# A change to a kernel

A Trainium2 kernel in raw Bass. Each change is traced through the code before it is run; then its result is given, and at the end why.

## The inputs

From the reference program:

~~~python
D_MODEL = 1024
BATCH = 1
SEQ = 256
DEPTH = 1
CHUNK = 64
D_MIX = D_MODEL
CONV_WIDTH = D_MIX // 2
CONV_GROUPS = 8
CONV_K = 3
HGRN_WIDTH = D_MIX - CONV_WIDTH
HGRN_HEADS = 4
HGRN_DK = HGRN_WIDTH // HGRN_HEADS
HGRN_DV = HGRN_WIDTH // HGRN_HEADS
N_PROJ_SLOTS = 7
PROJ_WIDTH = 3 * CONV_WIDTH + 4 * HGRN_WIDTH
MEM_LEN = 256
XATTN_HEADS = 4
XATTN_HEAD_DIM = D_MODEL // XATTN_HEADS
N_GROUPS = 4
EXPERTS_PER_GROUP = 4
N_EXPERTS = N_GROUPS * EXPERTS_PER_GROUP
TOPK_IN_GROUP = 2
D_EXPERT = D_MODEL // 2
EPS = 1e-6
D_RNN = 1344
LRU_BLOCKS = 4
LRU_BLOCK_W = D_RNN // LRU_BLOCKS
CONV_W = 4
LRU_C = 8.0
N_HEADS = 16
HEAD_DIM = 64
N_KV_GROUPS = 4
HEADS_PER_GROUP = N_HEADS // N_KV_GROUPS
CMP_BLOCK = 32
CMP_STRIDE = 16
SEL_BLOCK = 64
N_SELECT = 16
WINDOW = 512
PHI_HIDDEN = 256
Q_BLOCK = 32
SEL_FORCED = 1e4
NEG_INF = -1e30
REL_BUCKETS = 32
REL_MAX_DIST = 128
D_FF = 4 * D_MODEL
NORM_EPS = 1e-6
Q_W = N_HEADS * HEAD_DIM
KV_W = N_KV_GROUPS * HEAD_DIM
def setup_inputs(seed=0):
    out = dict(first_inputs(seed))
    for name, value in second_inputs(seed + 1).items():
        if name != "x":
            out[name + "_2"] = value
    return out
def setup_inputs(seed=0):
    import zlib
    import numpy as np
    out = dict(_drawn_inputs(seed))
    spreads = {}
    factors = {'hgrn_norm': 3.069,
     'xattn_norm': 8.0,
     'mem_norm': 8.0,
     'b_group': 59.445,
     'b_expert': 24.98,
     'gate_a_b_2': 8.0,
     'gate_x_b_2': 5.295,
     'phi_k_pe_2': 8.0,
     'phi_v_pe_2': 3.624,
     'q_norm_2': 8.0,
     'kc_norm_2': 8.0,
     'ks_norm_2': 8.0,
     'kw_norm_2': 8.0,
     'ffn_norm': 5.204}
    for name, (base, spread) in spreads.items():
        noise = np.random.default_rng([zlib.crc32(name.encode()), seed]).standard_normal(out[name].shape)
        drawn = base * np.exp(spread * noise) if base else spread * noise
        out[name] = __import__('jax').numpy.asarray(drawn.astype(out[name].dtype))
    for name, factor in factors.items():
        out[name] = (out[name] * factor).astype(out[name].dtype)
    return out
~~~

## The kernel

This version passes the check below. Parts that the changes do not touch are left out, as marked.

~~~python
from contextlib import ExitStack
import numpy as np
import concourse.bass as bass
from concourse import mybir
F32 = mybir.dt.float32
F32R = mybir.dt.float32r
ALU = mybir.AluOpType
ACT = mybir.ActivationFunctionType
AX = mybir.AxisListType
EPS = 1e-6
SLOT = 2048
RING = 4
# ... lines 13 to 23 left out
    def add(name, js, parts=128, n=2048):
# ... lines 25 to 27 left out
        add(t, range(2 if t in ("hf", "hq", "hi", "hg", "cc", "cx", "cb") else 4))
# ... lines 29 to 85 left out
n_sq n_rs n_dg n_ev n_mu n_hi n_lo sw_hi sw sv_d sv_a sp ev_a ev_d x_add xf x4
hi_eo hg_f hg_k hg_ln hg_b hg_eb hg_kd0 hg_kd1 hg_kd hg_qe kdt hs_d hs_e hs_k hs_q hs_sm
ya_h ya hs_s os_q os_v os_r os_s os_o yb0 yb_h yb
xs_mx xs_e xs_p xt_a xt_d xo_c xo_h xo hh_h hh r_lg r_bi cmb oh pa og xn xn_h xn_l xg pt ht_h ht_l ht_p y_h y_l bi_t bc_z bl_h bl gn_c gn hr_q hr_r hr_v hr qn
# ... lines 90 to 92 left out
ACT_READS = ([("hf", 0), ("hf", 1), ("hq", 0), ("hq", 1), ("hi", 0), ("hi", 1)] + [("k", j) for j in range(4)]
             + [("v", j) for j in range(4)] + [("hg", 0), ("hg", 1), ("cc", 0), ("cc", 1)] + [("q", j) for j in range(4)]
             + [("silu", x_) for x_ in range(EXPERTS)] + [(t, i) for t in ("ksvs", "kwvw", "q2a", "q2b") for i in range(2)]
             + [("ug", 0), ("ug", 1), ("w1", 0), ("w1", 1)] + [("ug", j) for j in range(2, 6)]
             + [(t, j) for t in ("ga", "gb") for j in range(4)] + [(t, j) for t, j in RNN if t == "ur"] + [("min", j) for j in range(16)])
DVE_READS = ([("cx", 0), ("cx", 1), ("cb", 0), ("cb", 1)] + [("hid", x_) for x_ in range(EXPERTS)] + [("kcvc", 0), ("kcvc", 1)])
# ... lines 99 to 104 stand in the diff
             ("ur", 5), ("step", 0, 2), ("step", 1, 0), ("conv", 5), ("lru", 2), ("step", 0, 3), ("step", 1, 1), ("step", 0, 4), ("gates", 2),
             ("pb", 0), ("step", 1, 2), ("step", 2, 0), ("pbe", 0), ("lru", 3), ("step", 1, 3), ("step", 2, 1), ("step", 1, 4), ("gates", 3),
             ("pb", 1), ("step", 2, 2), ("step", 3, 0), ("pbe", 1), ("pb", 2), ("step", 2, 3), ("step", 3, 1), ("pbe", 2),
             ("pb", 3), ("step", 2, 4), ("step", 3, 2), ("pbe", 3), ("step", 3, 3), ("step", 3, 4),
             ("pa", 0), ("pa", 1), ("pae", 0), ("pa", 2), ("pa", 3), ("pae", 1), ("pa", 4), ("pa", 5), ("pae", 2), ("pa", 6), ("pa", 7), ("pae", 3)]
def build(nc, x, mem, cst, sml, bcon, fng, moe, weights, table, out):
    plan = unit_plan()
    at = {key: n for n, (key, _, _) in enumerate(plan)}
# ... lines 113 to 116 left out
    slots, before = [], []
    extra = range(at["up", 0], at["down", 2 * EXPERTS - 1] + 1)
    last = {}
    for n in range(len(plan)):
        allowed = range(RING + 2) if n in extra else range(RING)
        slot = min(allowed, key=lambda a: (last.get(a, -1), a))
        slots.append(slot)
        before.append(last.get(slot))
        last[slot] = n
    lows = {}
    for n, (key, _, _) in enumerate(plan):
# ... lines 128 to 132 left out
    with ExitStack() as ctx:
# ... lines 134 to 160 left out
        banks = [ctx.enter_context(nc.psum_tensor(f"bank{i}", [128, 512], F32)) for i in range(8)]
        def C(name):
            return Ct[:, c_at[name][0]:c_at[name][1]]
        def S(name):
            return St[:, s_at[name][0]:s_at[name][1]]
# ... lines 166 to 182 left out
        HF, HQ, KK, B_, EB, QE, KD = (room(1024).rearrange("p (h t) -> p h t", h=4) for _ in range(7))
        V_, VE, VO, KDT = (room(1024).rearrange("p (i f) -> p i f", i=2) for _ in range(4))
# ... lines 185 to 187 left out
        MEMX = room(2048).rearrange("p (i f) -> p i f", i=2)
        E_ = [room(1024) for _ in range(3)]
        ORH = room2(1024).re("p (h t) -> p h t", h=4)
# ... lines 191 to 193 left out
        SG = MEMX[:, 1, :].rearrange("p (h t) -> p h t", h=4)
        YA, OR, YAH = (at_word(area0 + a, 1024).re("p (h t) -> p h t", h=4) for a in (4096, 4096 + 2048, 4096 + 3072))
        SR = [E_[2][:, 0:512], E_[2][:, 512:1024], MEMX[:, 0, 0:512], MEMX[:, 0, 512:1024]]
        SR = [r.rearrange("p (h v) -> p h v", h=4) for r in SR]
        SM = [E_[hp][:, 0:512].rearrange("p (a t) -> p a t", t=128) for hp in range(2)]
        O2, RS = HQ, KD
# ... lines 200 to 263 left out
        BL = [BLP[:, 960 * p:960 * p + 960].re("p (i g c) -> p i g c", i=16, g=4) for p in range(2)]
# ... lines 265 to 293 left out
        cw2 = S("cw2")[0:112, :].rearrange("p (j c) -> p j c", j=4)
        cb2 = S("cb2")[0:112, :]
# ... lines 296 to 303 left out
        TURNS = [(0, X, S("g_mix"), XT, XH, False), (1, MEMX, S("g_mem"), MT, MTH, False), (2, X, S("g_xa"), XT, XH, False),
                 (3, X, S("g_ffn"), XT, XH, False), (4, X, gain2, XR, XRH, True), (4, X, gain2, XT, XH, False),
                 (5, X, S("g_mlp"), XT, XH, False)]
        SUMS = [0, 4, 8, 12, 16, 24]
        SCALES = [0, 2, 4, 6, 8, 12]
        bank_at, full = {}, {}
# ... lines 310 to 315 left out
                return spare[slots[n] - RING][0:parts, 0:w]
            return ring[0:parts, slots[n] * SLOT:slots[n] * SLOT + w]
        def head(h):
# ... lines 319 to 324 stand in the diff
        @block.tensor
        def _(e):
            rotation = [list(range(8)), 0]
            freed = {}
            done = Chain(s["pe_done"])
            begun, ended = set(), set()
            def let_go():
                begun.difference_update(ended)
                ended.clear()
            def take(key):
                order = [b for b in rotation[0]]
                while order[rotation[1] % len(order)] in begun:
                    rotation[1] += 1
                b = order[rotation[1] % len(order)]
                rotation[1] += 1
                bank_at[key] = b
                if b in freed:
                    e.wait_ge(s[freed[b][0]], freed[b][1])
                return b
# ... lines 344 to 347 left out
            def turn(q, a):
                _, src, _, _, _, back = TURNS[q]
                i, hf = a // 2, a % 2
                b = take(("turn", q, a))
                for j in range(4):
                    m = e.matmul(banks[b][:, j * 128:(j + 1) * 128], src[:, i, (4 * hf + j) * 128:(4 * hf + j + 1) * 128],
# ... lines 354 to 435 left out
            for j, c in ((1, 0), (1, 1)):
                proj_t("hf", j, c, 8, 128, XTT, "ev_a")
            for j in range(2):
                for c in range(2):
                    proj_t("hq", j, c, 8, 128, XTT, "ev_a")
# ... lines 441 to 448 left out
            def fill_kv(f):
                if f == 0:
                    wait_turn(1)
                if f < len(FILL_KV):
                    name, j, c = FILL_KV[f]
                    if name == "k":
                        proj_t("k", j, c, 8, 128, (MT, MTH), "ev_a")
# ... lines 456 to 459 left out
            for i in range(2):
                b = take(("kdt", i))
                e.wait_ge(s["hg_kd"], 1)
                for h in range(4):
# ... lines 464 to 531 stand in the diff
                e.wait_ge(s["x_add"], a + 1)
                turn(2, a)
            scale_row(2)
            for j in range(4):
                for c in range(2):
                    proj_t("q", j, c, 8, 128, XTT, "ev_a", turned=2 if (j, c) == (0, 0) else None)
            e.wait_ge(s["ev_a"], READ_AT["q", 3])
            for h in range(4):
                b = take(("xs", h))
# ... lines 541 to 544 left out
                full["xs", h] = done(m)
                freed[b] = ("xs_e", h + 1)
            for h in range(4):
                b = take(("xt", h))
# ... lines 549 to 552 left out
                full["xt", h] = done(m)
                freed[b] = ("xt_d" if h % 2 else "xt_a", h // 2 + 1)
            for h in range(4):
                b = take(("xo", h))
# ... lines 557 to 616 left out
            def turn_hidden(x_):
                b = take(("th", x_))
                e.wait_ge(s["ev_d"], READ_AT["hid", x_])
# ... lines 620 to 695 left out
            def dense_lhs(k, i):
                if k % 2 == 0 and i == 0:
                    e.wait_ge(s["hh"], k // 2 + 1)
# ... lines 699 to 765 left out
            e.wait_ge(s["ev_a"], READ_AT["w1", 1])
# ... lines 767 to 994 left out
        def _(e):
            own = Chain(s["c_act"])
            reads = [0]
            def read_out(key, instruction):
                reads[0] += 1
                assert READ_AT[key] == reads[0], key
                instruction.then_inc(s["ev_a"], 1)
            def high(n):
                if n < len(plan):
# ... lines 1004 to 1006 left out
                    e.activation(high_of(n).r, slot_of(n).f, ACT.Copy).then_inc(s["w_hi"], 1)
# ... lines 1008 to 1016 left out
            def turn_high(q):
                _, _, _, dst, dst_high, _ = TURNS[q]
                for p in range(4):
                    e.wait_ge(s["n_mu"], 4 * q + p + 1)
                    e.activation(dst_high[pair(p)].r, dst[pair(p)].f, ACT.Copy).then_inc(s["n_hi"], 1)
# ... lines 1022 to 1037 left out
            e.activation(SH.r, WS.f, ACT.Copy).then_inc(s["sw_hi"], 1)
# ... lines 1039 to 1069 left out
            def fill_kv(f):
                if 1 <= f <= len(FILL_KV):
# ... lines 1072 to 1074 left out
                    if name == "v" and j % 2 == 1:
# ... lines 1076 to 1079 left out
                        read_out(("v", j - 1 + c), e.activation(VM[:, c, (j // 2) * 512:(j // 2 + 1) * 512],
                                                                banks[bank_at["v", j - 1, c]][:, :], ACT.Copy))
# ... lines 1082 to 1085 left out
            for i in range(2):
                e.wait_ge(s["pe_done"], full["kdt", i])
                e.activation(KDT[:, i, :], banks[bank_at["kdt", i]][:, :], ACT.Copy).then_inc(s["kdt"], 1)
            for r in range(16):
                ev = E_[r % 3][:, 0:64 * (16 - r)].rearrange("p (a t) -> p a t", a=64)
                e.wait_ge(s["hs_d"], r + 1)
                e.activation(ev, ev, ACT.Exp).then_inc(s["hs_e"], 1)
                fill_kv(2 + r)
            def fill_mix(f):
                if f >= 1:
                    name, j, c = FILL_MIX[f - 1]
                    if c == 1 and name == "hg":
                        wait_unit((name, j))
                        read_out((name, j), e.activation(SG[pair(j)], banks[bank_at[name, j]][:, :].rearrange("p (j t) -> p j t", j=2), ACT.Silu))
                    if c == 1 and name == "cc":
                        copy_out((name, j), CC[pair(j)])
                    if c == 1 and name == "cb":
                        e.wait_ge(s["ev_d"], READ_AT["cb", j])
# ... lines 1104 to 1123 stand in the diff
            e.dma_start(MOE, moe).then_inc(s["l_g"], 16)
            for a in range(4):
                e.wait_ge(s["x_add"], a + 1)
                square(2, X, a)
# ... lines 1128 to 1138 left out
            for h in (0, 2):
                e.wait_ge(s["pe_done"], full["xt", h])
                e.activation(PT[:, :, h, :], banks[bank_at["xt", h]][:, :].rearrange("p (m t) -> p m t", m=2), ACT.Copy).then_inc(s["xt_a"], 1)
            for h in range(4):
                e.wait_ge(s["pe_done"], full["xo", h])
                e.activation(OT[pair(h)].f, banks[bank_at["xo", h]][:, :].rearrange("p (c t) -> p c t", c=2), ACT.Copy).then_inc(s["xo_c"], 1)
                e.wait_ge(s["xo_c"], h + 1)
                e.activation(OTH[pair(h)].r, OT[pair(h)].f, ACT.Copy).then_inc(s["xo_h"], 1)
# ... lines 1147 to 1154 left out
            e.activation(LGT[0:20, :], banks[bank_at["rl"]][0:20, 0:256], ACT.Copy).then_inc(s["r_lg"], 1)
            ahead(("gate", 0))
            e.wait_ge(s["xn"], 1)
            e.activation(XMH.r, XM.f, ACT.Copy).then_inc(s["xn_h"], 1)
# ... lines 1159 to 1169 left out
            for a in range(2):
                e.wait_ge(*((s["ht_p"], 1) if a == 0 else (s["ev_d"], READ_AT["hid", 0])))
                e.activation(HI[pair(a)].r, HH[pair(a)].f, ACT.Copy).then_inc(s["hh_h"], 1)
            def gathered(g):
                for c in range(2):
                    for half, dst in enumerate((XGH, XG)):
                        e.wait_ge(s["pe_done"], full["xg", g, c, half])
                        if g >= 2:
                            e.wait_ge(s["w_used"], at["up", 2 * last_of(g - 2) + 1] + 1)
                        e.activation(dst[g % 2].r[:, 4 * c:4 * c + 4, :], banks[bank_at["xg", g, c, half]][:, :].rearrange("p (c s) -> p c s", c=4),
                                     ACT.Copy).then_inc(s["xg"], 1)
            def hidden_high(x_):
# ... lines 1182 to 1184 left out
                e.activation(HTH[x_ % 2].r, banks[bank_at["th", x_]][:, :].rearrange("p (c s) -> p c s", c=4), ACT.Copy).then_inc(s["ht_h"], 1)
            def outcome_high(g):
# ... lines 1187 to 1189 left out
                for h in range(2):
                    e.activation(YEH.r[:, h, :], banks[bank_at["dn", g, h]][:, :], ACT.Copy).then_inc(s["y_h"], 1)
# ... lines 1192 to 1194 left out
            for x_ in range(1, EXPERTS):
# ... lines 1196 to 1201 left out
                if x_ >= 3:
                    e.wait_ge(s["ev_d"], READ_AT["hid", x_ - 2])
# ... lines 1204 to 1224 left out
            def block_high(p):
                e.wait_ge(s["ev_d"], READ_AT["kcvc", p])
                e.activation(BLH[:, 960 * p:960 * p + 960].r, BLP[:, 960 * p:960 * p + 960].f, ACT.Copy).then_inc(s["bl_h"], 1)
# ... lines 1228 to 1256 left out
            e.activation(GNT[0:48, :], banks[bank_at["gn"]][0:48, 0:256], ACT.Copy).then_inc(s["gn_c"], 1)
            e.wait_ge(s["ev_a"], READ_AT["q2b", 1])
            for i in range(2):
                if i == 1:
                    e.wait_ge(s["hr_r"], 1)
                e.activation(sqv[:, 0:1536], QK[:, i * 1536:(i + 1) * 1536], ACT.Square).then_inc(s["hr_q"], 1)
            e.wait_ge(s["hr_v"], 1)
            e.activation(hr, hr, ACT.Sqrt).then_inc(s["hr"], 1)
# ... lines 1265 to 1284 left out
            e.activation(KCN[0:15, :, 0, :], banks[b][0:15, 0:256].rearrange("p (g d) -> p g d", g=4), ACT.Copy).then_inc(s["kc_v"], 1)
            ahead(("ug", 3))
            gelu_out(3)
            for sg in range(4):
                e.wait_ge(s["pe_done"], full["kt", sg])
                e.activation(KT[:, sg // 2, 2 * (sg % 2):2 * (sg % 2) + 2, :], banks[bank_at["kt", sg]][:, :].rearrange("p (j t) -> p j t", j=2),
                             ACT.Copy, scale=S("kn")[:, sg // 2:sg // 2 + 1]).then_inc(s["kt"], 1)
# ... lines 1292 to 1297 left out
            for gh in range(2):
                e.wait_ge(s["pe_done"], full["pct", gh])
                e.activation(PCT[:, 2 * gh:2 * gh + 2, :], banks[bank_at["pct", gh]][:, :].rearrange("p (j t) -> p j t", j=2), ACT.Copy).then_inc(s["pct"], 1)
            def turned_p(g):
# ... lines 1302 to 1304 left out
                e.activation(PTb[g % 4][:, 0:256], banks[bank_at["at0", g // 2]][:, 256 * (g % 2):256 * (g % 2) + 256], ACT.Copy).then_inc(s["at_ta"], 1)
                e.wait_ge(s["pe_done"], full["at1", g])
                e.activation(PTb[g % 4][:, 256:768], banks[bank_at["at1", g]][:, :], ACT.Copy).then_inc(s["at_ta"], 1)
            for p in range(10):
# ... lines 1309 to 1327 left out
                if p >= 2:
                    e.wait_ge(s["pe_done"], full["ao", 2 * p - 3])
                    e.activation(YB.f[:, p - 2, :], banks[bank_at["ao", p - 2]][:, 256:512], ACT.Copy).then_inc(s["at_y"], 1)
            def lru_step(bk, step):
# ... lines 1332 to 1354 left out
                if step == 2:
                    e.wait_ge(s["lr_m"], bk + 1)
                    e.activation(M, M, ACT.Sqrt, scale=-1.0).then_inc(s["lr_sq"], 1)
                if step == 4:
                    xc = slice(3 * bk, 3 * bk + 3)
                    e.wait_ge(s["lr_gy"], bk + 1)
                    e.activation(GEH[:, xc, :].r, GE[:, xc, :].f, ACT.Copy).then_inc(s["gy_h"], 1)
            for what, *a in RNN_ORDER:
# ... lines 1363 to 1365 left out
                elif what == "conv":
# ... lines 1367 to 1378 left out
                    e.activation(XCH[pair(j)].r, XC[pair(j)].f, ACT.Copy).then_inc(s["xc_h"], 1)
                elif what == "ybs":
                    e.wait_ge(s["at_y"], 2 * j + 2)
                    e.activation(YBH[pair(j)].r, YB[pair(j)].f, ACT.Copy).then_inc(s["yb2_h"], 1)
                elif what == "step":
                    lru_step(*a)
                elif what == "pae":
                    e.wait_ge(s["mg2d"], j + 1)
                    e.activation(GAH[pair(j)].r, GA[pair(j)].f, ACT.Copy).then_inc(s["mg_h"], 1)
# ... lines 1388 to 1393 left out
            def relu_out(j, u):
# ... lines 1395 to 1400 left out
                e.activation(ZH[j % 3][pair(u)].r, Z[j % 3][pair(u)].f, ACT.Copy).then_inc(s["z_h"], 1)
# ... lines 1402 to 1416 left out
        def _(e):
            own = Chain(s["c_dve"])
            reads = [0]
            def after(k):
                e.wait_ge(s["c_dve"], k)
# ... lines 1422 to 1433 left out
            def low_of(value, value_high):
                return e.tensor_tensor(value.r, value.f, value_high.r.bitcast(F32), ALU.subtract)
            def spread_gain(q, a):
# ... lines 1437 to 1439 left out
                e.tensor_tensor(dst[tile_cut(hf, 1 - i if back else i)].f, banks[bank_at["turn", q, a]][:, :].rearrange("p (j t) -> p j t", j=4),
                                gain_of[:, 4 * hf:4 * hf + 4].unsqueeze(2).to_broadcast([128, 4, 128]), ALU.mult).then_inc(s["n_ev"], 1)
            def diagonal(q, i):
# ... lines 1443 to 1445 left out
                e.tensor_scalar(dg[2 * (q % 2) + i], C("rev") if back else ident, rows[r][k][5], None, ALU.mult).then_inc(s["n_dg"], 1)
# ... lines 1447 to 1452 left out
            def turn_low(q, p):
                _, _, _, dst, dst_high, _ = TURNS[q]
                e.wait_ge(s["n_hi"], 4 * q + p + 1)
                low_of(dst[pair(p)], dst_high[pair(p)]).then_inc(s["n_lo"], 1)
# ... lines 1457 to 1505 left out
            low_of(WS, SH).then_inc(s["sw"], 1)
# ... lines 1507 to 1523 left out
            e.wait_ge(s["ev_a"], READ_AT["hf", 1])
# ... lines 1525 to 1543 left out
            for i in range(2):
                e.wait_ge(s["ev_a"], READ_AT["hi", i])
                e.tensor_scalar(VE[:, i, :], V_[:, i, :], C("par")[:, 0:1], None, ALU.mult)
                e.tensor_scalar(VO[:, i, :], V_[:, i, :], C("par")[:, 1:2], None, ALU.mult).then_inc(s["hi_eo"], 1)
            normalise(1)
            e.wait_ge(s["hg_b"], 1)
            e.tensor_tensor(kd16, b16[:, :, 15:16].to_broadcast([128, 64, 16]), b16, ALU.subtract).then_inc(s["hg_kd0"], 1)
# ... lines 1551 to 1555 left out
            for r in range(16):
                n = 16 - r
                ev = E_[r % 3][:, 0:64 * n].rearrange("p (a t) -> p a t", a=64)
                if r >= 3:
                    e.wait_ge(s["pe_done"], full["sc", r - 3])
                e.tensor_tensor(ev, b16[:, :, r:16], b16[:, :, r:r + 1].to_broadcast([128, 64, n]), ALU.subtract).then_inc(s["hs_d"], 1)
                e.wait_ge(s["hs_e"], r + 1)
# ... lines 1563 to 1577 stand in the diff
                        read_out((name, p), e.tensor_tensor(U[:, 2 * p:2 * p + 2, 2:258], banks[bank_at[name, p]][:, :].rearrange("p (j t) -> p j t", j=2),
                                                            CC[pair(p)], ALU.mult))
                        e.wait_ge(s["ev_d"], READ_AT["cx", p])
                        after(k_pad)
                        for h in (2 * p, 2 * p + 1):
                            after(own(e.tensor_scalar(CV[:, h, :], U[:, h, 0:256], cw[:, h:h + 1], None, ALU.mult)))
                            after(own(e.scalar_tensor_tensor(out=CV[:, h, :], in0=U[:, h, 1:257], scalar=cw[:, 4 + h:5 + h], in1=CV[:, h, :],
                                                             op0=ALU.mult, op1=ALU.add)))
                            after(own(e.scalar_tensor_tensor(out=CV[:, h, :], in0=U[:, h, 2:258], scalar=cw[:, 8 + h:9 + h], in1=CV[:, h, :],
                                                             op0=ALU.mult, op1=ALU.add)))
                    if c == 1 and name == "cb":
                        wait_unit((name, p))
                        read_out((name, p), e.tensor_tensor(YA.f[pair(p)], banks[bank_at[name, p]][:, :].rearrange("p (j t) -> p j t", j=2),
                                                            CV[pair(p)], ALU.mult))
                        e.wait_ge(s["ya_h"], p + 1)
# ... lines 1593 to 1598 stand in the diff
                e.wait_ge(s["pe_done"], full["ds", j - 1])
                if j == 1:
                    e.tensor_copy(dst, banks[b][:, :].rearrange("p (h v) -> p h v", h=4)).then_inc(s["hs_s"], 1)
                else:
                    if j >= 5:
                        e.wait_ge(s["pe_done"], full["o", j - 4])
                    e.wait_ge(s["hg_eb"], 1)
                    e.wait_ge(s["hs_s"], j - 1)
                    for h in range(4):
# ... lines 1608 to 1635 stand in the diff
            for j in range(4):
                ahead(("q", j))
            for h in range(4):
                a = slice(2 * h, 2 * h + 2)
# ... lines 1640 to 1643 left out
                after(own(e.reciprocal(xri[:, a], xsm[:, a])))
# ... lines 1645 to 1650 left out
            for h in range(4):
                e.wait_ge(s["xo_h"], h + 1)
                low_of(OT[pair(h)], OTH[pair(h)]).then_inc(s["xo"], 1)
# ... lines 1654 to 1656 left out
            def b4(a):
                return a.unsqueeze(2).to_broadcast([128, 2, 4])
            def first_of(dst, n, src, most):
                eq, c = hits[:, n], hits[:, 3 + n]
                after(own(e.tensor_reduce(most, src, AX.X, ALU.max)))
                after(own(e.tensor_tensor(eq[:, :, 1:5], src, b4(most), ALU.is_equal)))
                after(own(e.tensor_tensor_scan(c.rearrange("p i n -> p (i n)"), seg, eq.rearrange("p i n -> p (i n)"), 0.0, ALU.mult, ALU.max)))
                return e.tensor_tensor(dst, c[:, :, 1:5], c[:, :, 0:4], ALU.subtract)
            def route_group():
                e.wait_ge(s["pe_done"], full["rt"])
                e.tensor_tensor(LG, banks[bank_at["rt"]][:, 0:40].rearrange("p (i n) -> p i n", i=2),
                                S("br").unsqueeze(1).to_broadcast([128, 2, 20]), ALU.add).then_inc(s["r_bi"], 1)
# ... lines 1669 to 1721 left out
            def hidden(x_):
                wait_unit(("up", 2 * x_ + 1))
                e.wait_ge(s["ev_a"], READ_AT["silu", x_])
# ... lines 1725 to 1742 left out
                    e.tensor_tensor(xs, banks[bank_at["add", 3 + g, a]][:, :], xs, ALU.add).then_inc(s["x_add"], 1)
# ... lines 1744 to 1753 left out
            low_of(XM, XMH).then_inc(s["xn_l"], 1)
# ... lines 1755 to 1759 left out
            e.wait_ge(s["ev_a"], READ_AT["silu", 0])
# ... lines 1761 to 1766 left out
            for a in range(2):
                e.wait_ge(s["hh_h"], a + 1)
                low_of(HH[pair(a)], HI[pair(a)]).then_inc(s["hh"], 1)
# ... lines 1770 to 1812 left out
            def blocks(p):
                wait_unit(("kcvc", p))
                o = banks[bank_at["kcvc", p]][:, :].rearrange("p (j t) -> p j t", j=2)
                for g in range(4):
                    for par in range(2):
                        lo, hi = 64 * (g % 2), 64 * par
                        src, dst = o[lo:lo + 64, g // 2, :], BL[p].f[hi:hi + 64, :, g, :]
# ... lines 1820 to 1825 left out
                low_of(BLP[:, 960 * p:960 * p + 960], BLH[:, 960 * p:960 * p + 960]).then_inc(s["bl"], 1)
# ... lines 1827 to 1848 left out
            e.reciprocal(hr, hs).then_inc(s["hr_v"], 1)
# ... lines 1850 to 1867 left out
            e.tensor_scalar(cs, cs, 1.0 / 64, EPS, ALU.mult, ALU.add).then_inc(s["kc_m"], 1)
            e.wait_ge(s["kc_p"], 1)
            e.tensor_tensor(KCN[0:15, :, 1, :], kr, cs.unsqueeze(2).to_broadcast([15, 4, 64]), ALU.mult)
            e.tensor_tensor(KCN[0:15, :, 2, :], kr, cs.unsqueeze(2).to_broadcast([15, 4, 64]), ALU.mult).then_inc(s["kc_n"], 1)
# ... lines 1872 to 1877 left out
            e.tensor_scalar(KCT.rearrange("p g c -> p (g c)"), banks[bank_at["kct"]][:, 0:60], S("kcn"), None, ALU.mult).then_inc(s["kct"], 1)
# ... lines 1879 to 1889 left out
            e.tensor_tensor(cf, cf, cm.unsqueeze(2).to_broadcast([128, 32, 15]), ALU.subtract).then_inc(s["cs_m"], 1)
# ... lines 1891 to 1909 left out
            for p in range(8):
                for h in (2 * p, 2 * p + 1):
# ... lines 1912 to 1915 left out
                    e.tensor_tensor(P0, banks[bank_at["as0", h]][:, 0:256].rearrange("p (s n) -> p s n", s=2),
                                    BI0[:, h, :].unsqueeze(1).to_broadcast([128, 2, 128]), ALU.add).then_inc(s["at_ev"], 1)
                    e.wait_ge(s["pe_done"], full["as1", h])
                    e.tensor_tensor(P1, banks[bank_at["as1", h]][:, :].rearrange("p (s n) -> p s n", s=2),
                                    BI1[:, h, :].unsqueeze(1).to_broadcast([128, 2, 256]), ALU.add).then_inc(s["at_ev"], 1)
# ... lines 1921 to 1931 left out
            def lru_step(bk, step):
# ... lines 1933 to 1943 left out
                if step == 4:
                    xc = slice(3 * bk, 3 * bk + 3)
                    e.wait_ge(s["gy_h"], bk + 1)
                    low_of(GE[:, xc, :], GEH[:, xc, :]).then_inc(s["gy"], 1)
            for what, *a in RNN_ORDER:
# ... lines 1949 to 1951 left out
                elif what == "conv":
                    e.wait_ge(s["ev_a"], READ_AT["ur", j])
# ... lines 1954 to 1962 left out
                    low_of(XC[pair(j)], XCH[pair(j)]).then_inc(s["xc"], 1)
                elif what == "ybs":
                    e.wait_ge(s["yb2_h"], j + 1)
                    low_of(YB[pair(j)], YBH[pair(j)]).then_inc(s["yb2"], 1)
                elif what == "step":
                    lru_step(*a)
                elif what == "pbe":
                    wait_unit(("pb", j))
                    e.wait_ge(s["ev_a"], READ_AT["gb", j])
                    e.scalar_tensor_tensor(out=GB[pair(j)], in0=GB[pair(j)], scalar=1.0, in1=banks[bank_at["pb", j]][:, :].rearrange("p (c t) -> p c t", c=2),
                                           op0=ALU.add, op1=ALU.mult).then_inc(s["gb_o"], 1)
                elif what == "pae":
                    wait_unit(("pa", 2 * j + 1))
                    e.wait_ge(s["ev_a"], READ_AT["ga", j])
# ... lines 1977 to 1979 left out
                    low_of(GA[pair(j)], GAH[pair(j)]).then_inc(s["mg"], 1)
# ... lines 1981 to 1983 left out
            def squared(j, u):
                e.wait_ge(s["ev_a"], READ_AT["min", 2 * j + u])
# ... lines 1986 to 1988 left out
                low_of(zz, ZH[j % 3][pair(u)]).then_inc(s["z"], 1)
# ... lines 1990 to 2009 left out
        def _(e):
# ... lines 2011 to 2015 left out
            half = C("nh")[:, 0:1]
            def scales(r):
                for i in range(2):
# ... lines 2019 to 2025 left out
                    e.tensor_tensor(t[5], t[5], half, ALU.pow).then_inc(s["n_rs"], 1)
            def scales_of_two(r):
                for i in range(2):
# ... lines 2029 to 2041 left out
                    e.tensor_tensor(t[5], t[5], half, ALU.pow).then_inc(s["n_rs"], 1)
                for i in range(2):
                    e.tensor_tensor(rows[r][i][4], rows[r][i][4], half, ALU.pow).then_inc(s["n_rs"], 1)
# ... lines 2045 to 2051 left out
            e.wait_ge(s["ev_a"], READ_AT["hq", 1])
            e.tensor_tensor(QE, EB, HQ, ALU.mult).then_inc(s["hg_qe"], 1)
            for r in range(16):
                ev = E_[r % 3][:, 0:64 * (16 - r)].rearrange("p (a t) -> p a t", a=64)
                e.wait_ge(s["hs_k"], r + 1)
                e.tensor_tensor(ev, ev, q16[:, :, r:16], ALU.mult).then_inc(s["hs_q"], 1)
# ... lines 2058 to 2063 left out
            e.tensor_tensor(cs, cs, C("nh")[0:15, 0:4], ALU.pow).then_inc(s["kc_p"], 1)
# ... lines 2065 to 2109 left out
        def _(e):
            e.dma_start(X[:, 1, :], x[:, 1, :]).then_inc(s["l_x1"], 16)
            e.dma_start(Ct[:, 0:CST_FIRST], cst[:, 0:CST_FIRST]).then_inc(s["l_c"], 16)
            for n, (key, parts, w) in enumerate(plan):
# ... lines 2114 to 2122 left out
                if name in ("gate", "up", "down") and j >= 32:
# ... lines 2124 to 2128 left out
                    src = weights[bass.ds(start, parts * w)].rearrange("(p f) -> p f", p=parts)
                else:
                    src = weights[offset_of[key]:offset_of[key] + parts * w].rearrange("(p f) -> p f", p=parts)
                e.dma_start(slot_of(n).f, src).then_inc(s[f"w{slots[n]}"], 16)
# ... lines 2133 to 2162 left out
    I = {k: _np.asarray(v) for k, v in inputs.items()}
# ... lines 2164 to 2260 left out
~~~

## The check

Each version is built for the chip and then run in the instruction-level simulator with its race detector on. The run must end, and the outputs must be finite and agree with the reference within bounds. A version can fail by a data race, a semaphore race, a deadlock, NaN or inf, wrong values, a read of memory that it has not written, or a refusal by the build. The simulator fills memory that was never written with NaN and refuses most reads of bytes that still belong to an earlier tile.

## Change 1, to the kernel above

~~~diff
--- before.py
+++ after.py
@@ -99,6 +99,7 @@
 READ_AT = {key: n + 1 for keys in (ACT_READS, DVE_READS) for n, key in enumerate(keys)}
 FILL_KV = [("k", j, c) for j in range(4) for c in range(2)] + [("v", 2 * j + u, i) for j in range(2) for u in range(2) for i in range(2)]
 FILL_MIX = [(t, j, c) for t in ("hg", "cc", "cx", "cb") for j in range(2) for c in range(2)]
+MIX_AT = {j: f + 1 for f, j in enumerate(j for j in range(1, 16) if j not in (4, 8, 12))}
 FILL_GATE = [(t, j, c) for t in ("ga", "gb") for j in range(4) for c in range(2)]
 RNN_ORDER = [("ur", 0), ("conv", 0), ("ur", 1), ("ybs", 0), ("conv", 1), ("ur", 2), ("ybs", 1), ("conv", 2), ("ur", 3), ("ybs", 2),
              ("conv", 3), ("lru", 0), ("ybs", 3), ("gates", 0), ("ur", 4), ("step", 0, 0), ("conv", 4), ("lru", 1), ("step", 0, 1), ("gates", 1),
@@ -319,6 +320,8 @@
             return 64 * (h % 2), h // 2, h // 4
         def tile_cut(c, i):
             return (slice(None), slice(4 * c, 4 * c + 4), slice(i * 128, (i + 1) * 128))
+        def half(i):
+            return slice(None), slice(0, 4), slice(128 * i, 128 * i + 128)
         def pair(p):
             return (slice(None), slice(2 * p, 2 * p + 2))
         block = ctx.enter_context(nc.Block())
@@ -464,68 +467,87 @@
                     m = e.transpose(banks[b][:, h * 128:(h + 1) * 128], KD[:, h, i * 128:(i + 1) * 128], ident)
                 full["kdt", i] = done(m)
                 freed[b] = ("kdt", i + 1)
-            sc = [take(("sc", hp)) for hp in range(2)]
+            sc = [take(("sc", i)) for i in range(2)]
             rotation[0] = [b for b in range(8) if b not in sc]
             for r in range(16):
                 n = 16 - r
-                ev = E_[r % 3][:, 0:64 * n].rearrange("p (a t) -> p a t", a=64)
+                ev = E_[r % 3][:, 0:64 * n].rearrange("p (h c t) -> p h c t", h=4, c=16)
                 fill_kv(2 + r)
                 e.wait_ge(s["hs_q"], r + 1)
-                for hp in range(2):
-                    o = banks[sc[hp]][:, :].rearrange("p (a t) -> p a t", t=16)[:, :, r:16]
-                    m = e.matmul(o, C("sel")[:, 15 - r:15 - r + 128], ev[:, 32 * hp:32 * hp + 32, :], start=r == 0, stop=r == 15)
+                for i in range(2):
+                    o = banks[sc[i]][:, :].rearrange("p (h c t) -> p h c t", h=4, c=8)[:, :, :, r:16]
+                    m = e.matmul(o, C("sel")[:, 15 - r:15 - r + 128], ev[:, :, 8 * i:8 * i + 8, :], start=r == 0, stop=r == 15)
                 full["sc", r] = done(m)
             def fill_mix(f):
                 name, j, c = FILL_MIX[f]
                 proj_t(name, j, c, 8, 128, XTT, "ev_a" if name in ("hg", "cc") else "ev_d")
             fill_mix(0)
             e.wait_ge(s["ev_a"], READ_AT["hi", 1])
-            for hp in range(2):
-                e.wait_ge(s["hs_sm"], hp + 1)
-                for hh in range(2):
-                    for i in range(2):
-                        h = 2 * hp + hh
-                        e.matmul(banks[sc[hp]][:, hh * 256 + i * 128:hh * 256 + (i + 1) * 128], V_[:, i, h * 128:(h + 1) * 128],
-                                 SM[hp][:, 2 * hh + i, :], start=hh == 0 and i == 0, stop=False, skip_group_check=True)
+            for i in range(2):
+                e.wait_ge(s["hs_sm"], i + 1)
+                for h in range(4):
+                    e.matmul(banks[sc[i]][:, h * 128:(h + 1) * 128], V_[:, i, h * 128:(h + 1) * 128], SM[i][:, h, :],
+                             start=h == 0, stop=False, skip_group_check=True)
             e.wait_ge(s["kdt"], 2)
             e.wait_ge(s["hi_eo"], 2)
-            def put_ds(j):
-                i, q, src = j // 8, (j % 8) // 2, VO if j % 2 else VE
-                b = take(("ds", j))
+            let_go()
+            for j in range(4):
+                take(("ds", j))
+            four = [bank_at["ds", j] for j in range(4)]
+            rotation[0] = [b for b in rotation[0] if b not in four]
+            def put_ds(*js):
                 for h in range(4):
-                    m = e.matmul(banks[b][:, h * 128:(h + 1) * 128], KDT[32 * q:32 * q + 32, i, h * 128:(h + 1) * 128],
-                                 src[32 * q:32 * q + 32, i, h * 128:(h + 1) * 128], start=True, stop=True)
-                full["ds", j] = done(m)
-                freed[b] = ("hs_s", j + 1)
-            put_ds(0)
+                    for j in js:
+                        i, q, src = j // 8, (j % 8) // 2, VO if j % 2 else VE
+                        bank_at["ds", j] = four[j % 4]
+                        if h == 0 and j >= 4:
+                            e.wait_ge(s["hs_s"], j - 3)
+                        m = e.matmul(banks[four[j % 4]][:, h * 128:(h + 1) * 128], KDT[32 * q:32 * q + 32, i, h * 128:(h + 1) * 128],
+                                     src[32 * q:32 * q + 32, i, h * 128:(h + 1) * 128], start=True, stop=True)
+                        if h == 3:
+                            full["ds", j] = done(m)
+            def sum_rows(i):
+                let_go()
+                b = take(("os", i))
+                e.wait_ge(s["os_q"], i + 1)
+                full["os", i] = done(e.matmul(banks[b][:, :].rearrange("p (h t) -> p h t", h=4), C("ones"), O2[half(i)], start=True, stop=True))
+                freed[b] = ("os_v", i + 1)
+            put_ds(0, 2)
+            put_ds(1, 3)
             for j in range(1, 16):
-                if j < 15:
-                    put_ds(j)
-                if j < 12:
-                    fill_mix(j)
+                if j in MIX_AT:
+                    fill_mix(MIX_AT[j])
                 e.wait_ge(s["hs_s"], j)
                 e.wait_ge(s["hg_qe"], 1)
+                i = j // 8
                 for h in range(4):
-                    c0 = (h % 2) * 256 + 16 * j
-                    m = e.matmul(banks[sc[h // 2]][:, c0:c0 + 16], SR[j % 4][:, h, :], QE[:, h, 16 * j:16 * j + 16],
-                                 start=False, stop=j == 15, skip_group_check=True)
+                    c0 = h * 128 + 16 * (j % 8)
+                    m = e.matmul(banks[sc[i]][:, c0:c0 + 16], SR[j % 4][:, h, :], QE[:, h, 16 * j:16 * j + 16],
+                                 start=False, stop=j % 8 == 7, skip_group_check=True)
                 full["o", j] = done(m)
-            fill_mix(12)
-            for hp in range(2):
-                b = take(("os", hp))
-                e.wait_ge(s["os_q"], hp + 1)
-                full["os", hp] = done(e.matmul(banks[b][:, :], C("ones"), O2[:, 2 * hp:2 * hp + 2, :], start=True, stop=True))
-                freed[b] = ("os_v", hp + 1)
-                freed[sc[hp]] = ("os_o", hp + 1)
-            for f in range(13, 16):
+                if j in (3, 4, 7, 8, 11):
+                    put_ds(j + 1, j + 3)
+                if j == 12:
+                    put_ds(13)
+                if j == 9:
+                    sum_rows(0)
+            for j in range(11, 15):
+                freed[four[j % 4]] = ("hs_s", j + 1)
+            two = list(rotation[0])
+            rotation[0], rotation[1] = four + two, 0
+            fill_mix(13)
+            sum_rows(1)
+            for i in range(2):
+                freed[sc[i]] = ("os_o", i + 1)
+            for f in range(14, 16):
                 fill_mix(f)
-            rotation[0] = list(range(8))
+            rotation[0], rotation[1] = four[2:] + two + sc + four[:2], 0
             def y_lhs(k, i):
                 cut = (slice(None), k % 4, slice(i * 128, (i + 1) * 128))
                 if k == 0 and i == 0:
                     e.wait_ge(s["ya"], 2)
-                if k == 4 and i == 0:
-                    e.wait_ge(s["yb"], 2)
+                if k == 4:
+                    e.wait_ge(s["yb"], i + 1)
                 return (YAH[cut], YA[cut]) if k < 4 else (ORH[cut], OR[cut])
             add_back(0, [("out", j) for j in range(4)], y_lhs)
             for a in range(4):
@@ -1104,20 +1126,32 @@
                         e.activation(YAH[pair(j)].r, YA[pair(j)].f, ACT.Copy).then_inc(s["ya_h"], 1)
                 if f < len(FILL_MIX) and FILL_MIX[f][2] == 0:
                     ahead(FILL_MIX[f][:2])
-            for f in range(12):
+            def squares_of_half(i):
+                e.wait_ge(s["pe_done"], full["o", 8 * i + 7])
+                e.activation(O2[half(i)], banks[bank_at["sc", i]][:, :].rearrange("p (h t) -> p h t", h=4), ACT.Square).then_inc(s["os_q"], 1)
+            def root_of_half(i):
+                e.wait_ge(s["os_r"], i + 1)
+                e.activation(RS[half(i)], RS[half(i)], ACT.Sqrt).then_inc(s["os_s"], 1)
+            def high_of_half(i):
+                e.wait_ge(s["yb0"], i + 1)
+                e.activation(ORH[half(i)].r, OR[half(i)].f, ACT.Copy).then_inc(s["yb_h"], 1)
+            for f in range(8):
                 fill_mix(f)
-            e.wait_ge(s["pe_done"], full["o", 15])
-            for hp in range(2):
-                e.activation(O2[pair(hp)], banks[bank_at["sc", hp]][:, :].rearrange("p (h t) -> p h t", h=2), ACT.Square).then_inc(s["os_q"], 1)
+            squares_of_half(0)
+            fill_mix(8)
+            fill_mix(9)
+            root_of_half(0)
+            fill_mix(10)
+            fill_mix(11)
+            high_of_half(0)
             fill_mix(12)
-            for hp in range(2):
-                e.wait_ge(s["os_r"], hp + 1)
-                e.activation(RS[pair(hp)], RS[pair(hp)], ACT.Sqrt).then_inc(s["os_s"], 1)
-            for f in range(13, 17):
-                fill_mix(f)
-            for hp in range(2):
-                e.wait_ge(s["yb0"], hp + 1)
-                e.activation(ORH[pair(hp)].r, OR[pair(hp)].f, ACT.Copy).then_inc(s["yb_h"], 1)
+            squares_of_half(1)
+            fill_mix(13)
+            root_of_half(1)
+            fill_mix(14)
+            fill_mix(15)
+            high_of_half(1)
+            fill_mix(16)
             for j in range(4):
                 ahead(("out", j))
             e.wait_ge(s["x_add"], 4)
@@ -1563,15 +1597,19 @@
                 e.tensor_tensor(ev, ev, k16[:, :, r:r + 1].to_broadcast([128, 64, n]), ALU.mult).then_inc(s["hs_k"], 1)
                 fill_kv(2 + r)
             e.wait_ge(s["pe_done"], full["sc", 15])
-            for hp in range(2):
-                e.tensor_tensor(SM[hp], banks[bank_at["sc", hp]][:, :].rearrange("p (a t) -> p a t", t=128),
+            for i in range(2):
+                e.tensor_tensor(SM[i], banks[bank_at["sc", i]][:, :].rearrange("p (a t) -> p a t", t=128),
                                 C("bdiag").unsqueeze(1).to_broadcast([128, 4, 128]), ALU.mult).then_inc(s["hs_sm"], 1)
             wait_unit(("v", 3))
             k_pad = own(e.memset(U[:, :, 0:2], 0.0))
             cw = S("cw")
+            gated = []
             def fill_mix(f):
                 if f >= 1:
                     name, p, c = FILL_MIX[f - 1]
+                    if c == 1 and name == "hg":
+                        e.wait_ge(s["ev_a"], READ_AT["hg", p])
+                        gated.append(own(e.tensor_tensor(SG[pair(p)], SG[pair(p)], S("hn")[:, 2 * p:2 * p + 2].unsqueeze(2).to_broadcast([128, 2, 256]), ALU.mult)))
                     if c == 1 and name == "cx":
                         wait_unit((name, p))
                         e.wait_ge(s["ev_a"], READ_AT["cc", p])
@@ -1593,6 +1631,23 @@
                         low_of(YA[pair(p)], YAH[pair(p)]).then_inc(s["ya"], 1)
                 if f < len(FILL_MIX) and FILL_MIX[f][2] == 0:
                     ahead(FILL_MIX[f][:2])
+            def gate_half(i):
+                e.wait_ge(s["os_q"], i + 1)
+                after(gated[-1])
+                e.tensor_tensor(OR[half(i)].f, banks[bank_at["sc", i]][:, :].rearrange("p (h t) -> p h t", h=4), SG[half(i)], ALU.mult).then_inc(s["os_o"], 1)
+            def mean_of_half(i):
+                e.wait_ge(s["pe_done"], full["os", i])
+                e.tensor_scalar(RS[half(i)], banks[bank_at["os", i]][:, :].rearrange("p (h t) -> p h t", h=4), 1.0 / 128, EPS,
+                                ALU.mult, ALU.add).then_inc(s["os_v"], 1)
+                e.wait_ge(s["os_v"], i + 1)
+                e.reciprocal(RS[half(i)], RS[half(i)]).then_inc(s["os_r"], 1)
+            def scale_half(i):
+                e.wait_ge(s["os_s"], i + 1)
+                e.wait_ge(s["os_o"], i + 1)
+                e.tensor_tensor(OR[half(i)].f, OR[half(i)].f, RS[half(i)], ALU.mult).then_inc(s["yb0"], 1)
+            def low_of_half(i):
+                e.wait_ge(s["yb_h"], i + 1)
+                low_of(OR[half(i)], ORH[half(i)]).then_inc(s["yb"], 1)
             fill_mix(0)
             for j in range(1, 16):
                 dst, b = SR[j % 4], bank_at["ds", j - 1]
@@ -1608,28 +1663,24 @@
                         m = e.scalar_tensor_tensor(out=dst[:, h, :], in0=SR[(j - 1) % 4][:, h, :], scalar=EB[:, h, 16 * (j - 1) + 15:16 * (j - 1) + 16],
                                                    in1=banks[b][:, h * 128:(h + 1) * 128], op0=ALU.mult, op1=ALU.add)
                     m.then_inc(s["hs_s"], 1)
-                if j < 12:
-                    fill_mix(j)
-            fill_mix(12)
-            for hp in range(2):
-                e.wait_ge(s["pe_done"], full["os", hp])
-                e.tensor_scalar(RS[pair(hp)], banks[bank_at["os", hp]][:, :].rearrange("p (h t) -> p h t", h=2), 1.0 / 128, EPS,
-                                ALU.mult, ALU.add).then_inc(s["os_v"], 1)
-                e.wait_ge(s["os_v"], hp + 1)
-                e.reciprocal(RS[pair(hp)], RS[pair(hp)]).then_inc(s["os_r"], 1)
-            for f in range(13, 17):
-                fill_mix(f)
-            for hp in range(2):
-                e.wait_ge(s["os_s"], hp + 1)
-                for h in (2 * hp, 2 * hp + 1):
-                    m = e.scalar_tensor_tensor(out=OR.f[:, h, :], in0=banks[bank_at["sc", hp]][:, (h % 2) * 256:(h % 2) * 256 + 256],
-                                               scalar=S("hn")[:, h:h + 1], in1=RS[:, h, :], op0=ALU.mult, op1=ALU.mult)
-                m.then_inc(s["os_o"], 1)
-                e.wait_ge(s["os_o"], hp + 1)
-                e.wait_ge(s["ev_a"], READ_AT["hg", 1])
-                e.tensor_tensor(OR.f[pair(hp)], OR.f[pair(hp)], SG[pair(hp)], ALU.mult).then_inc(s["yb0"], 1)
-                e.wait_ge(s["yb_h"], hp + 1)
-                low_of(OR[pair(hp)], ORH[pair(hp)]).then_inc(s["yb"], 1)
+                if j in MIX_AT:
+                    fill_mix(MIX_AT[j])
+                if j == 8:
+                    gate_half(0)
+                if j == 10:
+                    mean_of_half(0)
+                if j == 12:
+                    scale_half(0)
+                if j == 13:
+                    low_of_half(0)
+            gate_half(1)
+            mean_of_half(1)
+            fill_mix(13)
+            fill_mix(14)
+            scale_half(1)
+            fill_mix(15)
+            low_of_half(1)
+            fill_mix(16)
             for j in range(4):
                 ahead(("out", j))
             add_and_turn(0, ("out", 3), 2)
~~~

### Trace

1. The hunks in order.
- `MIX_AT` maps j = 1..15 without 4, 8, 12 to f = 1..12.
- `half(i)` selects four heads by 128 tokens.
- PE scores: banks `sc[0]`, `sc[1]` are split by token half instead of by head pair.
- PE ds: four fixed banks `four`, `put_ds` in pairs, two banks left for `fill_mix` and `os`. `sum_rows(0)` moves to j=9. The rotation lists change, and `y_lhs` waits `yb` per i.
- ACT: squares, root and high copy per half, between mixes.
- DVE: `SM` per half, SG scaled by `hn` in place, and `gate_half`, `mean_of_half`, `scale_half`, `low_of_half` spread over the loop.

2. Scores. `ev` is 64·n columns, a = 16·h + c, so "(h c t)" with h=4, c=16 is the same order. For i=1, `ev[:, :, 8:16, :]` is tokens 128..255. The output is "(h c t)", h=4, c=8, t=16: 512 columns, one bank. At r=0 `start` covers all 512, and later r add to columns r..15 of each chunk. Output and moving operand have three free dims, which fits the four-pattern form.

3. V product. `SM[i]` is 4×128 columns, h by query, and `bdiag` is 128 wide. The matmul for h=0 has start=True and clears the bits of the whole bank. The Trainium skill's PSUM page says later writes without it overwrite where bits are clear, so h=1..3 land clean. The DVE read of scores ended before, by `hs_sm` ≥ i+1. The later o matmuls add at c0 = 128h + 16(j%8): j=7 gives 112 in `sc[0]`, j=8 gives 0 in `sc[1]`, j=15 gives 112. Every column is correct.

4. ds coverage. Calls: (0,2), (1,3), j=3 (4,6), j=4 (5,7), j=7 (8,10), j=8 (9,11), j=11 (12,14), j=12 (13): all 0..14. DVE trip j needs ds j-1. Trip 5 needs ds4, issued at PE j=3. Trip 9 needs ds8, from j=7. Trip 13 needs ds12, from j=11; trip 14 needs ds13, from j=12. Each is issued before PE waits for that `hs_s`.

5. ds bank reuse. ds6 uses `four[2]` after ds2, which DVE trip 3 reads; the wait is `hs_s` ≥ 3. ds14 waits 11, and ds10 was read in trip 11. Are two row tiles in one bank at once? Pair (0,2) has q=0 and q=1 but banks `four[0]` and `four[2]`. A bank changes row tile only after the `hs_s` wait, so no collision. `done(m)` sits on each bank's h=3, and matmuls complete in order.

6. Bank choice. `fill_mix(0)` holds one of six banks, so four takes find four distinct others. Two remain, one holding hg0. Could `take` spin with both in `begun`? Only one mix unit is open at once, and `sum_rows` calls `let_go()` first, at f=7, where cc1 has ended. The release inside `proj_t` is in unprinted lines. The old code ran eight units through six banks, so it must release ended ones somewhere.

7. Waits on those two banks. f=2 needs hg0 read and f=6 needs hg1 read, which ACT does at f=2 and 4 before the squares. `sum_rows(0)` at j=9 needs cc0 (ACT f=6) or cc1 (ACT f=8, after squares that need only o 7). f=10 at j=13 may need `os_v` 1, given in DVE trip 10. f=12 at j=15 needs cx0, read in DVE fill 10, trip 13. None needs a later PE instruction.

8. Deadlock over the first half. DVE trip 8 sets `hs_s` 8 and then waits `os_q` 1. ACT needs o 7, already issuable. DVE trip 10 waits os 0: PE j=9, which needs `os_q` 1 and `hs_s` 9. Trip 12 waits `os_s` 1: ACT root after fill 9. Trip 13 waits `yb_h` 1: ACT after fill 11. The `ahead` bodies are left out. Even if one waited for its own unit's end, PE does f=11 at j=14 before waiting `hs_s` 14, while DVE has already set 13. No cycle shows.

9. Second half. ACT squares(1) waits o 15. DVE gate(1) waits `os_q` 2. PE does f=13, part of the unit begun at f=12, then `sum_rows(1)` in `four[0]` with `hs_s` ≥ 13. Mean(1) releases ACT root(1), then ACT fill 14 gives `ya_h` for DVE fill 14. Scale(1), high(1), low(1) follow in matching order.

10. Readers of `sc`. ACT squares and DVE gate read the same bank. `gate_half` waits `os_q` i+1, so the reads are apart, and while half 0 is read PE writes only `sc[1]`. Reuse of `sc` waits `os_o` i+1, set by the last reader.

11. The gate. `gated` writes SG after `ev_a` for hg p. Both entries exist by DVE fill 4 at trip 5, before trip 8, and `after(gated[-1])` covers both on the in-order queue. `hn` for heads 2p, 2p+1 matches pair p. Product order changes, rounding only.

12. Early writes. `O2` = HQ is written after o 7. QE and `hs_q` 16 came before that in PE's waits. `RS` = KD comes after the kdt transposes.
Is OR safe? It lies at area0+4096+2048, an overlay whose neighbours are in omitted lines. Now OR is live before RS and while EB is read, so aliasing KD or EB would be fatal. If HF starts at 4096, the offsets 0, 2048, 3072 are HF, KK, B_, skipping exactly HQ = O2. KK and B_ are dead after the score loop. That reading fits, but no printed line proves it.

13. Rounding steps. `scale_half` waits both `os_s` and `os_o`, the high copy waits `yb0`, the low waits `yb_h`. `y_lhs` at k=4 waits `yb` i+1 and reads columns 128i..128i+127, exactly half i. `freed` for `four` is set to 12..15, matching the last readers of ds 11..14. The final list holds all eight banks.

14. Names. The gpsimd block rebinds `half` only in its own scope, and `gathered` only inside itself. The ACT and DVE uses see the new function.

15. Weighing. No certain fault shows. The riskiest access is OR written at DVE trip 8; for the bank it reads, `e.wait_ge(s["os_q"], i + 1)` closes it, while the overlay place rests on the offsets. The forecast is a pass, with wrong values from an alias as the main doubt.

Verdict before the run: it passes the check (chance of passing: 79 in 100).

### Result

The version passed the check. It also gave the right result on a Trainium2 chip.

## Why change 1 passed

A near version failed with a data race:

~~~text
PsumBankConflict: PSUM bank conflict (core 0): DVE READ(bank3) and the earlier Activation READ(bank3) both use PSUM bank 3, partitions 0-31, and nothing orders them: the earlier instruction is Activation instruction #85 and engine DVE is only synchronized with Activation instructions through #84.
Prior Instruction I-8679 : ACT Activation wait:S[s_pe_done]>=46 out=[dt.float32@f14_75_set:[[1024, 128], [256, 4], [1, 128]]] in=[dt.float32@bank3_set:[[512, 128], [1, 512]], 0, 1, 0] func=ActivationFunctionType.Square  update:S[s_os_q]++1
[cut]
~~~

From that version to this one:

~~~diff
--- before.py
+++ after.py
@@ -534,5 +534,6 @@
             for j in range(11, 15):
                 freed[four[j % 4]] = ("hs_s", j + 1)
-            rotation[0] = [b for b in range(8) if b not in sc]
+            two = list(rotation[0])
+            rotation[0], rotation[1] = four + two, 0
             fill_mix(13)
             sum_rows(1)
@@ -541,5 +542,5 @@
             for f in range(14, 16):
                 fill_mix(f)
-            rotation[0] = list(range(8))
+            rotation[0], rotation[1] = four[2:] + two + sc + four[:2], 0
             def y_lhs(k, i):
                 cut = (slice(None), k % 4, slice(i * 128, (i + 1) * 128))
@@ -1632,5 +1633,5 @@
                     ahead(FILL_MIX[f][:2])
             def gate_half(i):
-                e.wait_ge(s["pe_done"], full["o", 8 * i + 7])
+                e.wait_ge(s["os_q"], i + 1)
                 after(gated[-1])
                 e.tensor_tensor(OR[half(i)].f, banks[bank_at["sc", i]][:, :].rearrange("p (h t) -> p h t", h=4), SG[half(i)], ALU.mult).then_inc(s["os_o"], 1)
~~~

The Trainium skill's PSUM page gives the deciding rule: ScalarE and VectorE may not access one bank and quadrant at the same time, reads against reads included. After the last `o` matmul of half i, bank `sc[i]` has two readers: the ACT `Square` into `O2[half(i)]`, and the DVE multiply in `gate_half` that writes `OR`. `gate_half` holds them apart with `e.wait_ge(s["os_q"], i + 1)`, because `os_q` is incremented by the `Square` itself.

The near version waited there on `full["o", 8 * i + 7]`. Both engines could then start once the matmul ended. Its message names that pair: a DVE read of bank3 against an ACT `Square` that reads bank3 and updates `S[s_os_q]`, with DVE synchronized only through Activation #84 and the square being #85.

The old order was safe differently. DVE read `sc` only after `os_s`, which follows the squares on ACT's queue. Moving the gate ahead of the root removed that protection, and the `os_q` wait restores it.

The PE side holds too. While half 0 is read, the matmuls write `sc[1]`. Later takers of `sc` wait for `os_o`, the last reader's increment.

The trace in hindsight. Step 10 decided it, naming both readers of `sc` and the `os_q` wait. Step 6 rested on the unprinted release of ended banks and step 8 on the unprinted `ahead` bodies. Step 12 guessed where `HF` begins, and so which arrays `OR` overlays. The simulator pass settles these for the check, and the right result on the chip speaks against a live alias of `OR`.

To carry over. When a PSUM read is moved earlier in a reordered epilogue, list every other engine that reads the bank. Check that the new wait covers that reader's completion, by its own increment or that of a later compute instruction on its queue (not a trailing nop's), since a wait on the producing matmul alone leaves two readers free to collide.
